# GELU-gated product: mid-kernel output stores moved to the GpSimd queue with their own per-buffer completion semaphores

A Trainium2 kernel in Tile, reviewed for correctness before it was run.

## The reference

~~~python
import numpy as np
from scipy.special import erf
def setup_inputs():
    batch, seq, dim = (32, 512, 2048)
    return {'x': np.random.randn(batch, seq, dim).astype(np.float32)}
def reference(x: np.ndarray) -> np.ndarray:
    half_dim = x.shape[-1] // 2
    x1, x2 = (x[..., :half_dim].copy(), x[..., half_dim:].copy())
    gelu_x1 = 0.5 * x1 * (1 + erf(x1 / np.sqrt(2)))
    return (gelu_x1 * x2).astype(np.float32)
import numpy as _np_drawn
_drawn = setup_inputs
def setup_inputs():
    _np_drawn.random.seed(182683824)
    return _drawn()
~~~

## The kernel before

This version passed the check below.

~~~python
from contextlib import ExitStack
import concourse.bass as bass
import concourse.tile as tile
from concourse import bass_utils, mybir
from concourse._compat import with_exitstack
GELU = mybir.ActivationFunctionType.Gelu
@with_exitstack
def kernel_body(
    ctx: ExitStack,
    tc: tile.TileContext,
    x: bass.AP,
    out: bass.AP,
):
    nc = tc.nc
    P = nc.NUM_PARTITIONS
    x_flat = x.flatten_outer_dims()
    out_flat = out.flatten_outer_dims()
    n_rows, dim = x_flat.shape
    half = dim // 2
    R = 8
    x_t = x_flat.rearrange("(n p r) d -> n p r d", p=P, r=R)
    o_t = out_flat.rearrange("(n p r) d -> n p r d", p=P, r=R)
    n_tiles = x_t.shape[0]
    x_bufs = [nc.alloc_sbuf_tensor(f"x{k}_tile", [P, R, dim], x.dtype) for k in range(2)]
    o_bufs = [nc.alloc_sbuf_tensor(f"o{k}_tile", [P, R, half], out.dtype) for k in range(2)]
    first = [nc.alloc_semaphore(f"first{j}") for j in range(2)]
    ready = [nc.alloc_semaphore(f"ready{k}") for k in range(2)]
    gelu_done = nc.alloc_semaphore("gelu_done")
    mul_done = nc.alloc_semaphore("mul_done")
    tail_stored = nc.alloc_semaphore("tail_stored")
    n = {sem.name: 0 for sem in [*first, *ready, gelu_done, mul_done, tail_stored]}
    def counted(ins, sem, by):
        ins.then_inc(sem, by)
        n[sem.name] += by
    def load(i, rows, sem):
        ins = nc.sync.dma_start(out=x_bufs[i % 2][:, rows, :], in_=x_t[i][:, rows, :])
        counted(ins, sem, 16)
        return ins
    def store(queue, i, rows, sem):
        queue.wait_ge(mul_done, n[mul_done.name])
        counted(
            queue.dma_start(out=o_t[i][:, rows, :], in_=o_bufs[i % 2][:, rows, :]), sem, 16
        )
    for ins in (
        load(0, slice(0, 4), first[0]),
        load(0, slice(4, 8), first[1]),
        load(1, slice(0, 8), ready[1]),
    ):
        tc.no_tile_sem_insts.add(ins.ins.name)
    tc.close()
    tc.compile()
    for i in range(n_tiles):
        k = i % 2
        last = i == n_tiles - 1
        pieces = i == 0 or last
        steps = ((0, 2), (2, 4), (4, 8)) if pieces else ((0, 5), (5, 8))
        for lo, hi in steps:
            rows = slice(lo, hi)
            if i == 0 and lo % 4 == 0:
                nc.scalar.wait_ge(first[lo // 4], 16)
            elif lo == 0:
                nc.scalar.wait_ge(ready[k], n[ready[k].name])
            counted(
                nc.scalar.activation(
                    out=o_bufs[k][:, rows, :], in_=x_bufs[k][:, rows, :half], func=GELU
                ),
                gelu_done,
                1,
            )
            nc.vector.wait_ge(gelu_done, n[gelu_done.name])
            counted(
                nc.vector.tensor_mul(
                    out=o_bufs[k][:, rows, :],
                    in0=o_bufs[k][:, rows, :],
                    in1=x_bufs[k][:, rows, half:],
                ),
                mul_done,
                1,
            )
            if pieces and hi % 4 == 0:
                if last:
                    store(nc.sync, i, slice(hi - 4, hi), tail_stored)
                else:
                    store(nc.scalar, i, slice(hi - 4, hi), ready[k])
        if not pieces:
            if i == n_tiles - 2:
                store(nc.sync, i, slice(0, R), tail_stored)
            else:
                store(nc.scalar, i, slice(0, R), ready[k])
        if i + 2 < n_tiles:
            nc.sync.wait_ge(mul_done, n[mul_done.name])
            load(i + 2, slice(0, R), ready[k])
    nc.scalar.drain()
    for sem in (*first, *ready):
        nc.scalar.sem_clear(sem)
    nc.vector.drain()
    nc.vector.sem_clear(gelu_done)
    nc.sync.sem_clear(mul_done)
    nc.sync.wait_ge(tail_stored, n[tail_stored.name]).then_inc(
        tail_stored, -n[tail_stored.name]
    )
_INS = ['x']
_OUTS = [((32, 512, 1024), 'float32')]
def kernel(**inputs):
    import numpy as _np
    import concourse.bacc as _bacc
    import concourse.tile as _tile
    from concourse import mybir as _mybir
    from concourse.bass_utils import run_bass_kernel_spmd as _run
    nc = _bacc.Bacc("TRN2", target_bir_lowering=False, num_devices=1)
    arrays, args = {}, []
    for name in _INS:
        a = _np.ascontiguousarray(inputs[name])
        if a.dtype.kind in "iu":
            a = a.astype(_np.int64)
        arrays[f"in_{name}_dram"] = a
        args.append(nc.dram_tensor(f"in_{name}_dram", a.shape, _mybir.dt.from_np(a.dtype), kind="ExternalInput").ap())
    for i, (shape, dtype) in enumerate(_OUTS):
        dt = _mybir.dt.from_np(_np.dtype(dtype))
        args.append(nc.dram_tensor(f"out_{i}_dram", shape, dt, kind="ExternalOutput").ap())
    with _tile.TileContext(nc) as tc:
        kernel_body(tc, *args)
    r = _run(nc, [arrays], core_ids=[0])
    got = tuple(r.results[0][f"out_{i}_dram"] for i in range(len(_OUTS)))
    return got[0]
~~~

## The change

The kernel computes `gelu(x1) * x2` over 16 tiles of 1024 rows, with two input buffers and two output buffers and hand-written semaphores. The change takes the output stores of tiles 0 to 13 off the ScalarE queue, so that ScalarE no longer waits for each tile's multiply before starting the next tile's GELU. The stores are issued from GpSimd and counted on a new pair `stored[k]`, which leaves `ready[k]` to count loads alone. ScalarE waits on `stored[k]` before it overwrites an output buffer, and clears the new semaphores at the end.

~~~diff
--- before.py
+++ after.py
@@ -27,9 +27,13 @@
     ready = [nc.alloc_semaphore(f"ready{k}") for k in range(2)]
     gelu_done = nc.alloc_semaphore("gelu_done")
     mul_done = nc.alloc_semaphore("mul_done")
     tail_stored = nc.alloc_semaphore("tail_stored")
-    n = {sem.name: 0 for sem in [*first, *ready, gelu_done, mul_done, tail_stored]}
+    stored = [nc.alloc_semaphore(f"stored{k}") for k in range(2)]
+    n = {
+        sem.name: 0
+        for sem in [*first, *ready, *stored, gelu_done, mul_done, tail_stored]
+    }
     def counted(ins, sem, by):
         ins.then_inc(sem, by)
         n[sem.name] += by
     def load(i, rows, sem):
@@ -59,8 +63,10 @@
             if i == 0 and lo % 4 == 0:
                 nc.scalar.wait_ge(first[lo // 4], 16)
             elif lo == 0:
                 nc.scalar.wait_ge(ready[k], n[ready[k].name])
+            if lo == 0 and n[stored[k].name]:
+                nc.scalar.wait_ge(stored[k], n[stored[k].name])
             counted(
                 nc.scalar.activation(
                     out=o_bufs[k][:, rows, :], in_=x_bufs[k][:, rows, :half], func=GELU
                 ),
@@ -80,19 +86,19 @@
             if pieces and hi % 4 == 0:
                 if last:
                     store(nc.sync, i, slice(hi - 4, hi), tail_stored)
                 else:
-                    store(nc.scalar, i, slice(hi - 4, hi), ready[k])
+                    store(nc.gpsimd, i, slice(hi - 4, hi), stored[k])
         if not pieces:
             if i == n_tiles - 2:
                 store(nc.sync, i, slice(0, R), tail_stored)
             else:
-                store(nc.scalar, i, slice(0, R), ready[k])
+                store(nc.gpsimd, i, slice(0, R), stored[k])
         if i + 2 < n_tiles:
             nc.sync.wait_ge(mul_done, n[mul_done.name])
             load(i + 2, slice(0, R), ready[k])
     nc.scalar.drain()
-    for sem in (*first, *ready):
+    for sem in (*first, *ready, *stored):
         nc.scalar.sem_clear(sem)
     nc.vector.drain()
     nc.vector.sem_clear(gelu_done)
     nc.sync.sem_clear(mul_done)
~~~

## The check

The check is the build for the chip, then a run in the instruction-level simulator with its race detector on. The run must end, and the outputs must be finite and agree with the reference within bounds. The ways it can end:

A. it passes
B. a data race: two accesses to the same memory (SBUF, PSUM or DRAM) that nothing orders, a PSUM bank conflict among them
C. a semaphore race: a wait that different increments can meet, or an increment or clear that is not ordered with a wait and can change what the wait sees
D. deadlock or hang: instructions wait on each other for ever, whether the build finds the cycle, the simulator stops, or the run times out
E. NaN or inf turns up in an output or on the way
F. wrong values: finite, but they differ from the reference by more than the check allows
G. a read of memory that was never written or still holds another tile's data, or an access out of bounds
H. the build refuses the kernel: no space, an operand or instruction that the hardware rules do not allow, or a check of the builder such as low-precision accumulation
I. the chip stops the program with an error

## The review, before the run

The shape gives 16384 rows / (128·8) = 16 tiles. Tiles 0 and 15 run in three steps and the others in two, so `mul_done` and `gelu_done` each end at 3 + 14·2 + 3 = 34.

**Output buffers, the main risk.** ScalarE writes `o_bufs[k]`, VectorE rewrites it in place, and a DMA reads it. ScalarE used to be held by its own `mul_done` wait before each store, and that hold is gone.
- Reuse two tiles later is now guarded by `nc.scalar.wait_ge(stored[k], n[stored[k].name])` at `lo == 0`.
- Tile 0 adds 32 to `stored[0]` in two stores. Tile 2 waits for 32, so no wait sits at 16 where either store could satisfy it.
- Tiles 2, 4, …, 12 add 16 each, so tile 14 waits for 128. Tiles 1, 3, …, 13 add 16 each, so tile 15 waits for 112.
- Each wait equals every increment issued so far. The next store on that semaphore depends on work behind the wait.
- Tiles 0 and 1 skip the wait because the count is 0 and the buffer is fresh.
- Stores of tiles 14 and 15 go to `tail_stored`, and no later tile reuses those buffers.
- Each store follows `queue.wait_ge(mul_done, ...)` with the count of the multiplies it covers.

**ScalarE running ahead.** GELU of tile i+1 may now overlap the multiply of tile i. They use different buffers. Within a tile the steps touch disjoint rows. `gelu_done` may exceed VectorE's target, but it is raised in order by one engine, so `wait_ge` still names a definite step.

**Input buffers.** `load(i + 2, ...)` on sync still waits for all multiplies of tile i. Each multiply waited for its GELU, so both readers of `x_bufs[k]` are finished. `ready[k]` now counts only loads. Tile 1 waits for 16, tile 2 for 16 and tile 3 for 32. The load of tile i+2 cannot add to the semaphore before tile i's wait has passed. VectorE's read of the second half is ordered after the load through `gelu_done`.

**Clears.**
- `stored` is cleared by ScalarE, its only waiter, after waits at the full totals of 128 and 112. No increment can arrive later.
- `mul_done` is cleared by sync, and GpSimd is now a second waiter, so this place deserves the least trust. GpSimd's last wait is for tile 13, at value 29. It precedes the store that raises `stored[1]` to 112. ScalarE waits for that in tile 15, and its GELUs lead to the multiplies that raise `mul_done` to 34. Sync waits for 34 before its final store and then clears, so every GpSimd wait is ordered before the clear.
- `gelu_done`, `first` and `ready` keep their single waiting engine. `tail_stored` still ends at 48 and is subtracted by sync after its own wait.

**Deadlock.** GELU i needs store i−2, which needs multiply i−2, which needs GELU i−2. Load i+2 needs multiply i. All edges point to earlier tiles. Sync issues load 15 before the tile 14 store, and GpSimd's targets rise in program order.

**Build and space.** SBUF use is 2·64 + 2·32 = 192 KiB per partition, unchanged. The Trainium skill's SBUF page leaves about 208 KiB beside the descriptor scratch that GpSimd DMAs use. The stores are plain fp32 copies with no cast, which GpSimd may issue. Even at one descriptor per 4 KiB row, a full store has 1024 rows, 64 per engine, and `stored` limits how many are in flight. Two more semaphores still fit in the 256 on the core, of which some are reserved.

**DRAM and numerics.** Output rows are disjoint across stores. ScalarE has waited for every GpSimd store and sync for every tail store, so the output is complete at the end. The arithmetic and the slices are untouched.

The shared SBUF port between VectorE and GpSimd can delay descriptor writing, which costs time and not order.

Chances: A 0.91, B 0.02, C 0.03, D 0.01, E 0.003, F 0.007, G 0.005, H 0.01, I 0.005.

Forecast: A

## The result

The version passed the check. It also gave the right result on a Trainium2 chip.

## An earlier try

An earlier version of this change failed with a semaphore race:

~~~text
SemaphoreRace: Activation (I-260) waits for semaphore $107 stored0 >= 128 but is not ordered after Pool (I-291) (cleared it to 0), which can make it false again after Pool (I-243) (incremented it to 128) met it: on hardware the wait may pass before that, after it, or never.
~~~

From that version to this one:

~~~diff
--- before.py
+++ after.py
@@ -97,13 +97,10 @@
             nc.sync.wait_ge(mul_done, n[mul_done.name])
             load(i + 2, slice(0, R), ready[k])
     nc.scalar.drain()
-    for sem in (*first, *ready):
+    for sem in (*first, *ready, *stored):
         nc.scalar.sem_clear(sem)
     nc.vector.drain()
     nc.vector.sem_clear(gelu_done)
-    for sem in stored:
-        nc.gpsimd.wait_ge(sem, n[sem.name])
-        nc.gpsimd.sem_clear(sem)
     nc.sync.sem_clear(mul_done)
     nc.sync.wait_ge(tail_stored, n[tail_stored.name]).then_inc(
         tail_stored, -n[tail_stored.name]
~~~

## Which parts matter

Each of these was run through the same check:

- the change without its part at lines 63 to 63 (from `counted(`) of the kernel before: failed with a data race ("RaceCondition: Single-core race (core 0) / WRITE(o0_tile) without proper synchronization with prior op READ(o0_tile) that updates stored0 to 16, but this WRITE only waited on stored0 >= 0. The prior op is SDMA packets on SWDGE queue 0 (qPoolDynamic) engines 0,1,2,3,4,5,6,7,8,9,10,11,12,13,14,15 (#0 on engine 0). / Prior Instruction I-94 :  PL DMACopy wait:S[mul_done]>=2 out=[dt.float32@out_0_dram_set:[[8192, 128], [1, 4096]]] in=[dt.float32@o0_tile_set:[[8192, 128], [1, 4096]]] queue=qPoolDynamic mode=Copy oob_is_err=True cce_op=AluOpType.bypass single_p")
- the change without its part at lines 94 to 94 (from `for sem in (*first, *ready):`) of the kernel before: passed the check

## Why

The old kernel used one wait for two jobs. `ready[k]` counted the loads and the mid-kernel stores, so ScalarE's wait at `lo == 0` covered both the new input and the freed output buffer. The change splits that wait, and it holds because each job keeps its own.

**Reuse of `o_bufs[k]`.** The reader is the store DMA, and the next writer is the GELU two tiles later.
- The order comes from `nc.scalar.wait_ge(stored[k], n[stored[k].name])`.
- The run without this part decides it. It failed with a data race, `this WRITE only waited on stored0 >= 0`, against a store whose wait is `S[mul_done]>=2`.
- Only tile 0's first store waits for 2. In code order the next writer of those rows is tile 2's GELU. The printed message does not name the writing instruction.
- The wait values are exact. Tile 0 gives `stored[0]` 32, which is what tile 2 waits for. Tiles 2, 4, …, 12 add 6·16, giving 128 for tile 14. Tiles 1, 3, …, 13 add 7·16, giving 112 for tile 15.
- A slip to 16 for tile 2 would let one of tile 0's two stores stand for both (not run).

**Who clears `stored`.** The earlier try decides this.
- There GpSimd waited for the full count and then ran `nc.gpsimd.sem_clear(sem)`.
- Its store of tile 12 raises `stored0` to 128, and ScalarE's wait at 128 belongs to tile 14. GpSimd waits for the same 128.
- Nothing made GpSimd's clear come after ScalarE's wait. If the clear won, no later store would raise `stored0` again, so ScalarE could wait for ever. The tool reported the missing order: `is not ordered after Pool (I-291) (cleared it to 0)`.
- `stored1` had the same form in that version, but the tool names only `stored0`.
- In this version `for sem in (*first, *ready, *stored):` puts the clear on ScalarE, the only waiter. Its own program order places the clear after its last wait, and that wait already took every increment.

**Whether `stored` must be cleared.** The run that kept the old clear loop, without `*stored`, passed. The clear is therefore not what makes this check pass; its placement matters once it exists. The Trainium skill's DMA page says a DMA semaphore must be 0 at first use, so a second execution with leftover counts is the case a clear serves (not run).

**`mul_done`, cleared by sync.** GpSimd is a new waiter here.
- Its last wait is tile 13's, at 3 + 13·2 = 29.
- That wait precedes the store that raises `stored[1]` to 112. ScalarE waits for 112 before tile 15's GELU, and tile 15's multiplies bring `mul_done` to 34.
- Sync waits for 34 before its last store, and then runs `nc.sync.sem_clear(mul_done)`.
- The order therefore runs through the `stored` wait. No run removes a link of this chain other than that wait itself, and that run stopped at the data race.

**`x_bufs[k]`.** `nc.sync.wait_ge(mul_done, n[mul_done.name])` before each load in the loop is unchanged. Each counted multiply follows its GELU, so both readers are done. `ready[k]` now counts loads only, and each wait uses the load total issued so far.

The evidence does not settle whether moving the stores makes the kernel faster, nor how it behaves when executed repeatedly.

## On a chip

A run on a Trainium2 chip is shown to have given the right result, but one right result does not show repeated executions or every timing of GpSimd's stores against ScalarE and VectorE. The Trainium skill's SBUF page says that VectorE and GpSimd share a port pair and that VectorE's 2-port modes keep GpSimd from writing descriptors, but that `tensor_tensor`, the form of the multiply here, has no such mode and was not seen to stall a DMA. No timing is shown.

## The review in hindsight

The review was right. The deciding step was "`stored` is cleared by ScalarE, its only waiter, after waits at the full totals of 128 and 112." This is exactly the property that the earlier try lacked, since there GpSimd cleared a semaphore on which ScalarE still had a wait. The line on reuse, "Reuse two tiles later is now guarded by `nc.scalar.wait_ge(stored[k], n[stored[k].name])`", matches the run without that wait, which raced on `o0_tile`.

The review gave least trust to the clear of `mul_done` by sync, and closed it with a chain from GpSimd's wait at 29 through `stored[1]` at 112 to `mul_done` at 34. That is the one place in this kernel where a clear and a wait sit on different engines, so the attention was well placed. No flaw is seen in the reasoning on order. The remark that the shared port can delay descriptor writing is not supported for this multiply, but it concerns time alone.

It did not say that the check would pass without clearing `stored` at all, which the left-out run shows, but the forecast did not depend on it.

## What to carry to other kernels

When a store moves to another engine's queue, find every hazard that the old shared wait covered and give each its own wait; here, the run without the one on output reuse failed with a data race. For each semaphore that is cleared, list every engine that waits on it and show that the clear comes after the last of those waits. Reaching the full count on the clearing engine does not prove that another engine has passed its own wait at that count. Where one engine is the only waiter, consider first a clear on that engine after its last wait, and check that every increment has arrived by then and that none can follow.
